# A change to a kernel

A Trainium2 kernel in raw Bass for eight cores. Each change is traced through the code before it is run; then its result is given, and at the end why.

## The reference

~~~python
import jax, jax.numpy as jnp
from jax import lax
D_MODEL = 2048
BATCH = 4
SEQ = 2048
DEPTH = 1
DEC_BATCH = 128
DEC_SEQ = 4
PAST_LEN = 16384
MIX_WIDTH = D_MODEL
C_CONV = MIX_WIDTH // 2
C_POOL = MIX_WIDTH - C_CONV
CONV_HEADS = 8
CONV_HEAD_DIM = C_CONV // CONV_HEADS
CONV_WIDTH = 31
POOL_WINDOWS = (2, 4, 8, 16)
N_POOL_GROUPS = len(POOL_WINDOWS)
POOL_GROUP = C_POOL // N_POOL_GROUPS
MAX_WINDOW = max(POOL_WINDOWS)
D_FF = 4 * D_MODEL
N_META = 16
EPS = 1e-6
def rmsnorm(x, g):
    xf = x.astype(jnp.float32)
    y = xf * lax.rsqrt(jnp.mean(xf * xf, axis=-1, keepdims=True) + EPS)
    return (y * g.astype(jnp.float32)).astype(x.dtype)
def head_layernorm(u, g, b):
    n, t, c = u.shape
    uf = u.astype(jnp.float32).reshape(n, t, CONV_HEADS, CONV_HEAD_DIM)
    mu = jnp.mean(uf, axis=-1, keepdims=True)
    var = jnp.mean(jnp.square(uf - mu), axis=-1, keepdims=True)
    y = ((uf - mu) * lax.rsqrt(var + EPS)).reshape(n, t, c)
    return (y * g.astype(jnp.float32) + b.astype(jnp.float32)).astype(u.dtype)
def depthwise_causal_conv(u_full, w_dw, b_dw):
    c = u_full.shape[-1]
    y = lax.conv_general_dilated(
        u_full, w_dw[:, None, :].astype(u_full.dtype), window_strides=(1,), padding='VALID',
        dimension_numbers=('NWC', 'WIO', 'NWC'), feature_group_count=c)
    return y + b_dw.astype(y.dtype)
def multiscale_pool(hist, xb, pos0, w_pool, pool_scale):
    L = hist.shape[1]
    T = xb.shape[1]
    z = jnp.concatenate([hist, xb], axis=1).astype(jnp.float32)
    csum = jnp.concatenate([jnp.zeros_like(z[:, :1]), jnp.cumsum(z, axis=1)], axis=1)
    pos = jnp.arange(T, dtype=jnp.float32) + pos0
    xf = xb.astype(jnp.float32)
    outs = []
    for gi, w in enumerate(POOL_WINDOWS):
        sl = slice(gi * POOL_GROUP, (gi + 1) * POOL_GROUP)
        s = csum[:, L + 1:L + 1 + T, sl] - csum[:, L + 1 - w:L + 1 - w + T, sl]
        cnt = jnp.minimum(jnp.float32(w), pos + 1.0)
        d = s / cnt[None, :, None] - xf[..., sl]
        outs.append(jnp.einsum('btc,cd->btd', d, w_pool[gi].astype(jnp.float32)))
    y = jnp.concatenate(outs, axis=-1) * pool_scale.astype(jnp.float32)
    return y.astype(xb.dtype)
def mixer(h, conv_hist, pool_hist, pos0, w_in, w_dw, b_dw, ln_g, ln_b, w_pool, pool_scale, w_out):
    proj = jnp.einsum('btd,de->bte', h, w_in)
    a = proj[..., :C_CONV]
    gate = proj[..., C_CONV:2 * C_CONV]
    xb = proj[..., 2 * C_CONV:]
    u = a * jax.nn.sigmoid(gate)
    u_full = jnp.concatenate([conv_hist.astype(u.dtype), u], axis=1)
    c = depthwise_causal_conv(u_full, w_dw, b_dw)
    c = jax.nn.silu(head_layernorm(c, ln_g, ln_b))
    p = multiscale_pool(pool_hist.astype(xb.dtype), xb, pos0, w_pool, pool_scale)
    y = jnp.einsum('bte,ed->btd', jnp.concatenate([c, p], axis=-1), w_out)
    new_conv = u_full[:, -(CONV_WIDTH - 1):]
    new_pool = jnp.concatenate([pool_hist.astype(xb.dtype), xb], axis=1)[:, -(MAX_WINDOW - 1):]
    return y, new_conv, new_pool
def sq_relu_mlp(h, w_up, w_down):
    a = jax.nn.relu(jnp.einsum('btd,df->btf', h, w_up))
    return jnp.einsum('btf,fd->btd', a * a, w_down)
def setup_inputs(seed: int = 0) -> dict:
    key = jax.random.key(seed)
    ks = jax.random.split(key, 20)
    f32 = jnp.float32
    n = lambda k, s, sc: jax.random.normal(k, s, f32) * sc
    return {
        "x_prompt": n(ks[0], (BATCH, SEQ, D_MODEL), 1.0),
        "x_sample": n(ks[1], (DEC_BATCH, DEC_SEQ, D_MODEL), 1.0),
        "state_conv": n(ks[2], (DEPTH, DEC_BATCH, CONV_WIDTH - 1, C_CONV), 0.5),
        "state_pool": n(ks[3], (DEPTH, DEC_BATCH, MAX_WINDOW - 1, C_POOL), 1.0),
        "meta_tokens": n(ks[4], (N_META, D_MODEL), 1.0),
        "norm_mix_g": 1.0 + n(ks[5], (DEPTH, D_MODEL), 0.02),
        "w_in": n(ks[6], (DEPTH, D_MODEL, 2 * C_CONV + C_POOL), D_MODEL ** -0.5),
        "w_dw": n(ks[7], (DEPTH, CONV_WIDTH, C_CONV), CONV_WIDTH ** -0.5),
        "b_dw": n(ks[8], (DEPTH, C_CONV), 0.02),
        "conv_ln_g": 1.0 + n(ks[9], (DEPTH, C_CONV), 0.02),
        "conv_ln_b": n(ks[10], (DEPTH, C_CONV), 0.02),
        "w_pool": n(ks[11], (DEPTH, N_POOL_GROUPS, POOL_GROUP, POOL_GROUP), POOL_GROUP ** -0.5),
        "pool_scale": 1.0 + n(ks[12], (DEPTH, C_POOL), 0.1),
        "w_out": n(ks[13], (DEPTH, C_CONV + C_POOL, D_MODEL), (C_CONV + C_POOL) ** -0.5),
        "norm_ffn_g": 1.0 + n(ks[14], (DEPTH, D_MODEL), 0.02),
        "w_up": n(ks[15], (DEPTH, D_MODEL, D_FF), D_MODEL ** -0.5),
        "w_down": n(ks[16], (DEPTH, D_FF, D_MODEL), D_FF ** -0.5),
        "final_norm_g": 1.0 + n(ks[17], (D_MODEL,), 0.02),
    }
def reference(x_prompt, x_sample, state_conv, state_pool, meta_tokens, norm_mix_g, w_in, w_dw, b_dw,
              conv_ln_g, conv_ln_b, w_pool, pool_scale, w_out, norm_ffn_g, w_up, w_down, final_norm_g):
    meta = jnp.broadcast_to(meta_tokens.astype(x_prompt.dtype)[None], (x_prompt.shape[0], N_META, D_MODEL))
    xp = jnp.concatenate([meta, x_prompt], axis=1)
    xs = x_sample
    nb = xp.shape[0]
    zero_conv = jnp.zeros((nb, CONV_WIDTH - 1, C_CONV), xp.dtype)
    zero_pool = jnp.zeros((nb, MAX_WINDOW - 1, C_POOL), xp.dtype)
    conv_p, pool_p, conv_s, pool_s = [], [], [], []
    for l in range(DEPTH):
        wl = (w_in[l], w_dw[l], b_dw[l], conv_ln_g[l], conv_ln_b[l], w_pool[l], pool_scale[l], w_out[l])
        yp, cp, pp = mixer(rmsnorm(xp, norm_mix_g[l]), zero_conv, zero_pool, 0, *wl)
        xp = xp + yp
        xp = xp + sq_relu_mlp(rmsnorm(xp, norm_ffn_g[l]), w_up[l], w_down[l])
        ys, cs, ps = mixer(rmsnorm(xs, norm_mix_g[l]), state_conv[l], state_pool[l], PAST_LEN, *wl)
        xs = xs + ys
        xs = xs + sq_relu_mlp(rmsnorm(xs, norm_ffn_g[l]), w_up[l], w_down[l])
        conv_p.append(cp); pool_p.append(pp); conv_s.append(cs); pool_s.append(ps)
    y_prompt = rmsnorm(xp, final_norm_g)[:, N_META:]
    y_sample = rmsnorm(xs, final_norm_g)
    new_conv_prompt = jnp.stack(conv_p, axis=0)
    new_pool_prompt = jnp.stack(pool_p, axis=0)
    new_conv_sample = jnp.stack(conv_s, axis=0)
    new_pool_sample = jnp.stack(pool_s, axis=0)
    return (y_prompt, y_sample, new_conv_prompt, new_pool_prompt, new_conv_sample, new_pool_sample)
~~~

## The kernel

This version passes the check below. Parts that the changes do not touch are left out, as marked.

~~~python
import contextlib
import numpy as np
import concourse.bass as bass
import concourse.mybir as mybir
from concourse.bass_utils import run_bass_kernel_spmd
F32 = mybir.dt.float32
BF16 = mybir.dt.bfloat16
AF = mybir.ActivationFunctionType
ALU = mybir.AluOpType
D = 2048
NPR = 1024
NH = 30
NS = 64
NSEQ = 16
PC = NH + NPR
NCOL = PC + NS
NTOK = NPR + NS
CC = 1024
DFF = 8192
EPS = 1e-6
WINDOWS = (2, 4, 8, 16)
UW = 1608
RW = 1600
XW = PC + NSEQ * 19
NR = 9
ARENA_BYTES = 212800
def bc(ap, dims):
    return bass.AP(ap.tensor, ap.offset, [list(ap.ap[0])] + [list(d) for d in dims])
TB = [(0, 512), (512, 512), (1024, 94)]
TBK = [(0, 512), (512, 512), (1024, 64)]
NG, GF = 4, 16
CA, CB0, CC0 = (448, 640), (0, 320), (320, 128)
PASS_A = [(960, 128), (448, 512)]
ROWS_C = [(0, 4), (4, 4), (8, 4), (12, 3), (15, 1)]
NLATE = 7
def up_blocks(g, f):
    return (1, 2, 0) if (g, f) == (NG - 1, GF - 1) else (0, 1, 2)
FIRST = [("g", 0), ("g", 1), ("a", 0), ("a", 1)]
MAIN = [("g", 2), ("x", 6), ("cv", 0), ("a", 2), ("ln", 0), ("g", 3), ("cv", 1), ("a", 3), ("ln", 1), ("x", 5), ("cv", 2),
# ... lines 40 to 42 left out
CHUNKS = FIRST + [("x", 7)] + [it for it in MAIN if it[0] in "gax"]
ROW = {"a": 0, "g": CC, "x": 2 * CC}
GATE_FIRST = [(0, 0), (0, 2), (0, 1), (1, 0), (1, 2), (1, 1)]
GATE_ORDER = GATE_FIRST + [(j, tb) for j in range(2, 8) for tb in range(3)]
JOIN, SUM0, SUM2 = 5, 1, 7
def build():
    nc = bass.Bass("TRN2", target_bir_lowering=False)
    dr = lambda n, s, k="ExternalInput": nc.dram_tensor(n, s, F32, kind=k).ap()
    xs0_d = dr("xs0", [8, 128, 1024])
    xs1_d = dr("xs1", [8, 128, 1024])
    xs2_d = dr("xs2", [128, 16 * 94])
    xr_d = dr("xr", [4, 128, 4 * NTOK])
    wq_d = dr("w_first", [4, 128, D])
# ... lines 56 to 73 left out
    with contextlib.ExitStack() as st:
        arena = st.enter_context(nc.sbuf_tensor("arena", [128, ARENA_BYTES // 4], F32))
        psum = st.enter_context(nc.psum_tensor("psum", [128, 8, 512], F32))
        sem = lambda n: st.enter_context(nc.semaphore(n))
        def view(off, dtype, nelem):
            nb = nelem * (4 if dtype == F32 else 2)
            assert off % 4 == 0 and nb % 4 == 0 and off + nb <= ARENA_BYTES, (off, nb)
            v = arena[:, off // 4:(off + nb) // 4]
            return v if dtype == F32 else v.bitcast(dtype)
        cur = [0]
        def alloc(nbytes):
            o = cur[0]
            cur[0] += (nbytes + 31) // 32 * 32
            return o
# ... lines 88 to 92 left out
        o_ring = alloc(NR * 4096)
# ... lines 94 to 107 left out
        GV = view(o_gv, F32, 48).rearrange("p (k c) -> p k c", k=3)
        PRM = view(o_prm, F32, 32).rearrange("p (j k) -> p j k", j=8)
        TAP = view(o_tap, F32, 256).rearrange("p (j k) -> p j k", j=8)
        I32 = view(o_i32, F32, 32)
        EPSC = view(o_eps, F32, 1)
        WP = view(o_wp, BF16, 2048).rearrange("p (g k d) -> p g k d", g=4, k=2)
        RSB = view(o_rs, F32, NCOL)
        UFP = view(o_ufp, F32, 752).rearrange("p (j t) -> p j t", j=8)
        XFP = view(o_xfp, F32, 752).rearrange("p (j t) -> p j t", j=8)
        RING = [view(o_ring + s * 4096, BF16, D) for s in range(NR)]
        WQ = view(o_ring, BF16, 4 * D).rearrange("p (n q e) -> p n q e", n=4, q=4)
        W16 = [r.rearrange("p (c e) -> p c e", c=16) for r in RING]
        WL = [view(o_ht + i * 4096, BF16, D) for i in range(NLATE)]
        WL16 = [r.rearrange("p (c e) -> p c e", c=16) for r in WL]
        HT = view(o_ht, BF16, 16 * NCOL).rearrange("p (c t) -> p c t", c=16)
        H2T = view(o_ht, BF16, 16 * NTOK).rearrange("p (c t) -> p c t", c=16)
        HC = view(o_hc, BF16, 16 * NTOK).rearrange("p (c t) -> p c t", c=16)
        AT = view(o_hc, BF16, 16 * NTOK).rearrange("p (c t) -> p c t", c=16)
        XS0 = view(o_hc, F32, 16 * 512).rearrange("p (c t) -> p c t", c=16)
        XS1 = view(o_p, F32, 16 * 512).rearrange("p (c t) -> p c t", c=16)
        XS2 = view(o_z, F32, 16 * 94).rearrange("p (c t) -> p c t", c=16)
        SQP = [view(o_z + 6016 + s * 4096, F32, 1024) for s in range(2)]
        SQ2 = view(o_z + 6016 + 8192, F32, 16 * 94)
        ACCP = [view(o_z + 20224 + s * 4096, F32, 1024) for s in range(2)]
        ACC2 = view(o_z + 28416, F32, 94)
        AF2 = [view(o_hc + s * NCOL * 4, F32, NCOL) for s in range(2)]
        XB = [view(o_p + s * XW * 4, F32, XW) for s in range(2)]
        SAB = [view(o_p + (2 + s) * XW * 4, F32, XW) for s in range(2)]
        PD = [view(o_p + 4 * XW * 4 + s * XW * 2, BF16, XW) for s in range(4)]
        U = [view(o_u + s * UW * 2, BF16, UW) for s in range(3)]
        R0 = [view(o_z + q * RW * 2, BF16, RW) for q in range(4)]
        R1 = [view(o_hc + 6 * NTOK * 2 + q * RW * 2, BF16, RW) for q in range(4)]
        RBUF = [R1 if j in (1, 3, 5) else R0 for j in range(8)]
        RPREV = (None, None, 0, 1, 2, 3, 4, 6)
        RSEM = [int(j in (1, 3, 5)) for j in range(8)]
        RNUM = (1, 1, 2, 2, 3, 3, 4, 5)
        C32 = [view(o_c32 + s * NTOK * 4, F32, NTOK) for s in range(2)]
        V = view(o_v, F32, NTOK)
        CB = view(o_cb, BF16, NTOK)
        CSQ = view(o_cb + NTOK * 2, BF16, NTOK)
        WT = [view(o_wt + s * 2048, BF16, 1024).rearrange("p (q k m) -> p q k m", q=4, k=8) for s in range(2)]
        SIG = [view(o_sig + s * NCOL * 4, F32, NCOL) for s in range(2)]
        X1 = [view(o_p + d * NTOK * 4, F32, NTOK) for d in range(8)] + [view(o_z + d * NTOK * 4, F32, NTOK) for d in range(8)]
        X1Q = [view(o_p, F32, 4 * NTOK), view(o_p + 16 * NTOK, F32, 4 * NTOK), view(o_z, F32, 4 * NTOK), view(o_z + 16 * NTOK, F32, 4 * NTOK)]
        RR = [view(o_z + 8 * NTOK * 4 + s * 2048, F32, 512) for s in range(3)]
        SQL = [view(o_z + 8 * NTOK * 4 + s * 2560, F32, 640) for s in range(2)]
        ACC = view(o_z + 8 * NTOK * 4 + 3 * 2048, F32, NTOK)
        ACC4 = ACC[:, 512:1024]
        def bank(b, n=512):
            return psum[:, b, 0:n]
# ... lines 158 to 160 left out
        OPEN_UNITS, LATER = 15, (4, 5, 6, 0, 7, 3, 1, 2)
        def unit(name, engine, b=None, reads=1):
            n = len(reader_of)
            if b is None:
                b = LATER[(n - OPEN_UNITS) % 8]
            units[name] = n
            count[engine] += reads
            reader_of.append((engine, count[engine]))
            RANK[name] = count[engine]
            BANK[name], PREV[name] = b, last_in[b]
            last_in[b] = reader_of[-1]
# ... lines 172 to 183 left out
        for tb, b in enumerate((3, 1, 2)):
# ... lines 185 to 198 left out
        WO_ORDER = [(d, tb) for d in range(14) for tb in range(3)] + [(d, tb) for tb in range(3) for d in (14, 15)]
        for d, tb in WO_ORDER:
# ... lines 201 to 223 left out
        def done(name):
            return units[name] + 1
        LAST = [max(done((kind, j, tb)) for tb in range(3)) for kind, j in CHUNKS]
        LAST += [done(("wo", d, 2)) for d in range(16)]
        for g in range(NG):
            LAST += [done(("up", g, f, up_blocks(g, f)[2])) for f in range(GF)]
            if g < NG - 1:
                LAST += [done(("dn", g, d, 2)) for d in range(16)]
        BLK_WO, BLK_UP = 24, 40
        HTD, SQN, ACN = {}, {}, {}
        for tb in range(2):
            for p in range(8):
                late = 9 if tb else p >= 5
                HTD[(tb, p)] = SQN[(tb, p)] = p + 1 + late
                ACN[(tb, p)] = p + (11 if tb else 4 * (p >= 4))
        SQN[2], ACN[2] = 6, 7
        GI = {jt: n + 1 for n, jt in enumerate(GATE_ORDER)}
        RSI = {}
        for k in range(3):
# ... lines 243 to 246 left out
        s_unit = sem("unit_done")
        s_read = {"act": sem("act_read_bank"), "dve": sem("dve_read_bank")}
        s_w = [sem("w_in%d" % i) for i in range(NR)]
        s_wl = [sem("w_late_in%d" % i) for i in range(NLATE)]
        s_wq = [sem("w_first_in%d" % i) for i in range(4)]
        s_x0 = [sem("x0_in%d" % i) for i in range(8)]
        s_x1 = [sem("x1_in%d" % i) for i in range(8)]
        s_x2 = sem("x2_in")
# ... lines 255 to 260 left out
        s_sq, s_acc = sem("square"), sem("sum_step")
        s_hta, s_htd = sem("ht_act"), sem("ht_dve")
# ... lines 263 to 271 left out
        def sync_program():
            eng = nc.sync
            eng.dma_start(out=GV, in_=gv_d.rearrange("p (k c) -> p k c", k=3)).then_inc(s_gv, 16)
            for i in range(8):
                eng.dma_start(out=XS0[:, 2 * i:2 * i + 2, :], in_=xs0_d[i].rearrange("p (c t) -> p c t", c=2)).then_inc(s_x0[i], 16)
                if i == 3:
                    eng.dma_start(out=XS2, in_=xs2_d.rearrange("p (c t) -> p c t", c=16)).then_inc(s_x2, 16)
                    eng.wait_ge(s_wq[0], 16)
            eng.wait_ge(s_wq[2], 16)
            for i in range(8):
                eng.dma_start(out=XS1[:, 2 * i:2 * i + 2, :], in_=xs1_d[i].rearrange("p (c t) -> p c t", c=2)).then_inc(s_x1[i], 16)
            eng.dma_start(out=PRM, in_=prm_d.rearrange("p (j k) -> p j k", j=8)).then_inc(s_par, 16)
            eng.dma_start(out=TAP, in_=tap_d.rearrange("p (j k) -> p j k", j=8)).then_inc(s_par, 16)
            eng.dma_start(out=I32, in_=i32_d).then_inc(s_par, 16)
            def load_xhist(k):
                if k == 0:
                    eng.wait_ge(s_acc, ACN[(1, 7)])
                    eng.wait_ge(s_hta, 16)
                if k >= 2:
                    eng.wait_ge(s_pool, k - 1)
                eng.dma_start(out=XB[k % 2][:, PC:XW], in_=xph_d[7 - k]).then_inc(s_xh[k % 2], 16)
            def load_r(j):
                eng.wait_ge(s_read["dve"], max(RANK[("a", j, tb)] for tb in range(3)))
                eng.wait_ge(s_u, j + 1)
                if RPREV[j] is not None:
                    eng.wait_ge(s_unit, done(("cv", RPREV[j], 2)))
                for q in range(4):
                    eng.dma_start(out=RBUF[j][q], in_=bc(U[j % 3][32 * q:32 * q + 32, :], [[2, 4], [1, RW]])).then_inc(s_r[RSEM[j]], 16)
# ... lines 300 to 337 left out
        def gpsimd_program():
            eng = nc.gpsimd
            def load_w(b):
                if b < BLK_WO:
                    src = win_d[b - 4]
                elif b < BLK_UP:
                    src = wout_d[b - BLK_WO]
                else:
                    g, i = divmod(b - BLK_UP, 32)
                    src = wup_d[16 * g + i] if i < 16 else wdn_d[16 * g + i - 16]
                if b >= NR:
                    eng.wait_ge(s_unit, LAST[b - NR])
                eng.dma_start(out=RING[b % NR], in_=src).then_inc(s_w[b % NR], 16)
            def load_hist(j):
                if j >= 3:
                    eng.wait_ge(s_r[RSEM[j - 3]], 64 * RNUM[j - 3])
                eng.dma_start(out=U[j % 3][:, PC:PC + NSEQ * 34], in_=uch_d[j]).then_inc(s_hist[j % 3], 16)
            def sig_times_rs(j, tb):
                c0, n = TB[tb]
                eng.wait_ge(s_sig, GI[(j, tb)])
                eng.tensor_tensor(out=SIG[j % 2][:, c0:c0 + n], in0=SIG[j % 2][:, c0:c0 + n], in1=RSB[:, c0:c0 + n], op=ALU.mult
                                  ).then_inc(s_sgr, 1)
            for q in range(4):
                eng.dma_start(out=WQ[:, :, q, :], in_=wq_d[q].rearrange("p (n e) -> p n e", n=4)).then_inc(s_wq[q], 16)
            eng.memset(onesf, 1.0).then_inc(s_const, 1)
            eng.memset(onesb, 1.0 / 128.0).then_inc(s_const, 1)
            eng.memset(EPSC, EPS).then_inc(s_const, 1)
# ... lines 365 to 393 left out
        def tensor_program():
            eng = nc.tensor
            def begin(name):
                if PREV[name]:
                    engine, rank = PREV[name]
                    eng.wait_ge(s_read[engine], rank)
                return BANK[name]
            def weights(b):
                eng.wait_ge(s_w[b % NR], 16 * (b // NR + (b % NR >= 4)))
                return b % NR
            def proj(name, slot, tb):
                c0, n = TB[tb]
                b = begin(name)
                for c in range(16):
                    ins = eng.matmul(bank(b, n), W16[slot][:, c, :], HT[:, c, c0:c0 + n], start=(c == 0), stop=(c == 15))
                ins.then_inc(s_unit, 1)
            def sum_squares(k, tb, src, steps):
                c0, n = (TBK if k else TB)[tb]
                b = begin(("ss", k, tb))
                eng.wait_ge(s_acc, steps)
                eng.matmul(bank(b, n), onesf, src[:, c0:c0 + n], start=True, stop=True).then_inc(s_unit, 1)
            def sum_pairs(tb):
                b = begin(("ss", 0, tb))
                eng.wait_ge(s_acc, ACN[(tb, 7)])
                eng.matmul(bank(b), onesf, ACCP[tb][:, 0:512], start=True, stop=False)
                eng.matmul(bank(b), onesf, ACCP[tb][:, 512:1024], start=False, stop=True).then_inc(s_unit, 1)
            def scaled(tb, c):
                if c % 2 == 0:
                    eng.wait_ge(s_hta, 8 * tb + c // 2 + 1)
                else:
                    eng.wait_ge(s_htd, HTD[(tb, c // 2)])
            eng.wait_ge(s_const, 6)
            for c in range(16):
                if c % 4 == 0:
                    eng.wait_ge(s_wq[c // 4], 16)
                scaled(0, c)
                for n, (kind, j) in enumerate(FIRST):
                    b = begin((kind, j, 0))
                    ins = eng.matmul(bank(b), W16[n][:, c, :], HT[:, c, 0:512], start=(c == 0), stop=(c == 15))
                    if c == 15:
                        ins.then_inc(s_unit, 1)
            for c in range(16):
                scaled(1, c)
                for n, (kind, j) in enumerate(FIRST):
                    if n == 3 and c < JOIN:
                        continue
                    b = begin((kind, j, 1)) if c == (JOIN if n == 3 else 0) else BANK[(kind, j, 1)]
                    for k in range(JOIN + 1) if n == 3 and c == JOIN else (c,):
                        ins = eng.matmul(bank(b), W16[n][:, k, :], HT[:, k, 512:1024], start=(k == 0), stop=(k == 15))
                    if c == 15:
                        ins.then_inc(s_unit, 1)
                if c == SUM0:
                    sum_pairs(0)
                if c == SUM2:
                    b = begin(("ss", 0, 2))
                    eng.wait_ge(s_acc, ACN[2])
                    eng.matmul(bank(b, 94), onesf, ACC2, start=True, stop=True).then_inc(s_unit, 1)
                    b = begin("four")
                    for n in range(4):
                        for k in range(16):
                            ins = eng.matmul(bank(b)[:, 94 * n:94 * n + 94], W16[n][:, k, :], HT[:, k, 1024:NCOL], start=(k == 0),
                                             stop=(k == 15))
                    ins.then_inc(s_unit, 1)
            slot = weights(4)
            b = begin(("x", 7, 0))
            for c in range(16):
                ins = eng.matmul(bank(b), W16[slot][:, c, :], HT[:, c, 0:512], start=(c == 0), stop=(c == 15))
                if c == 7:
                    sum_pairs(1)
            ins.then_inc(s_unit, 1)
            proj(("x", 7, 1), slot, 1)
            proj(("x", 7, 2), slot, 2)
            def conv(j):
                eng.wait_ge(s_wt, j + 1)
                eng.wait_ge(s_r[RSEM[j]], 64 * RNUM[j])
                for tb, (c0, n) in enumerate(TBK):
                    b = begin(("cv", j, tb))
                    for k in range(8):
                        o = c0 + 8 * (k // 2) + k % 2
                        for q in range(4):
# ... lines 474 to 479 left out
                            ins = eng.matmul(dst, WT[j % 2][:, q, k, :], rhs, start=(k == 0), stop=(k == 7))
                    ins.then_inc(s_unit, 1)
            def layer_norm(j):
                eng.wait_ge(s_cb, 6 * j + 6)
                for tb, (c0, n) in enumerate(TBK):
                    b = begin(("mu", j, tb))
                    eng.matmul(bank(b, n), onesb, CB[:, c0:c0 + n], start=True, stop=True).then_inc(s_unit, 1)
                    b = begin(("e2", j, tb))
                    eng.matmul(bank(b, n), onesb, CSQ[:, c0:c0 + n], start=True, stop=True).then_inc(s_unit, 1)
            def pool_mm(gi):
                eng.wait_ge(s_wp, 16)
                eng.wait_ge(s_pool, 8 - 2 * gi)
                for tb, (c0, n) in enumerate(TBK):
                    for oc in range(2):
                        b = begin(("pm", gi, oc, tb))
                        for kc in range(2):
# ... lines 496 to 501 left out
                            ins = eng.matmul(out, WP[:, gi, kc, oc * 128:(oc + 1) * 128], rhs, start=(kc == 0), stop=(kc == 1))
                        ins.then_inc(s_unit, 1)
            def out_part(d, tb, slot, chunks, first, last):
                c0, n = TBK[tb]
                b = begin(("wo", d, tb)) if first else BANK[("wo", d, tb)]
                for c in chunks:
                    ins = eng.matmul(bank(b, n), W16[slot][:, c, :], HC[:, c, c0:c0 + n], start=(first and c == chunks[0]),
                                     stop=(last and c == chunks[-1]))
                if last:
                    ins.then_inc(s_unit, 1)
            most = [0, 1, 2, 3, 4, 5, 6] + list(range(10, 16))
            n = 5
# ... lines 514 to 562 left out
            def last_block(d):
                i = d - (16 - NLATE)
                if i < 0:
                    return W16[weights(BLK_UP + 32 * (NG - 1) + 16 + d)]
                eng.wait_ge(s_wl[i], 16)
                return WL16[i]
            def last_down(out, wd, c0, n):
                for f in range(16):
                    ins = eng.matmul(out, wd[:, f, :], AT[:, f, c0:c0 + n], start=(f == 0), stop=(f == 15))
                return ins
            def last_squares(k, c0, n, steps):
                b = begin(("ss", 2, k))
                eng.wait_ge(s_acc, steps)
                eng.matmul(bank(b, n), onesf, ACC[:, c0:c0 + n], start=True, stop=True).then_inc(s_unit, 1)
# ... lines 577 to 592 left out
            def rows_c(q):
                d0, nd = ROWS_C[q]
                b = begin(("dc", q))
                for i in range(nd):
                    ins = last_down(bank(b)[:, n * i:n * i + n], last_block(d0 + i), c0, n)
                    if q == 0 and i == 1:
                        last_squares(0, *CB0, ACC_B)
                ins.then_inc(s_unit, 1)
# ... lines 601 to 605 left out
            for i in range(4):
                eng.matmul(bank(b, n), onesf, ACC4[:, n * i:n * i + n], start=(i == 0), stop=False)
            eng.wait_ge(s_sq, SQ_LAST[("c", 3)])
            for i in range(3):
                eng.matmul(bank(b, n), onesf, SQL[1][:, n * i:n * i + n], start=False, stop=False)
            eng.wait_ge(s_sq, SQ_LAST[("c", 4)])
            eng.matmul(bank(b, n), onesf, SQL[0][:, 0:n], start=False, stop=True).then_inc(s_unit, 1)
        ACC_STEP, SQ_STEP = {}, {}
        na, ns = 18, 17
        for d, tb in WO_ORDER:
# ... lines 616 to 620 left out
        SQ_LAST, ACC_LAST = {}, {}
# ... lines 622 to 628 left out
        ACC_A, ACC_B, ACC_C = ACC_LAST[("a", 15)], ACC_LAST[("b", 15)], ACC_LAST[("c", 2)]
        def scalar_program():
            eng = nc.scalar
            def got(name):
                eng.wait_ge(s_unit, done(name))
                return BANK[name]
            def rsqrt_row(k, tb):
                c0, n = (TBK if k else TB)[tb]
                i = RSI[(k, tb)]
                b = got(("ss", k, tb))
                eng.activation(out=RSB[:, c0:c0 + n], in_=bank(b, n), func=AF.Ln, scale=1.0 / D, bias=EPSC).then_inc(s_read["act"], 1)
                eng.wait_ge(s_read["act"], RANK[("ss", k, tb)])
                eng.activation(out=RSB[:, c0:c0 + n], in_=RSB[:, c0:c0 + n], func=AF.Exp, scale=-0.5).then_inc(s_rs, 1)
            def prepare(tb, p):
                src = (XS0, XS1)[tb]
                eng.wait_ge((s_x0, s_x1)[tb][p], 16)
                eng.activation(out=HT[:, 2 * p, 512 * tb:512 * tb + 512], in_=src[:, 2 * p, :], func=AF.Identity,
                               scale=GV[:, 0, 2 * p:2 * p + 1]).then_inc(s_hta, 1)
                if p >= 3:
                    eng.wait_ge(s_acc, ACN[(tb, p - 2)])
                elif p >= 1 and tb == 1:
                    eng.wait_ge(s_acc, ACN[(0, 7)])
                dst = SQP[p % 2] if p else ACCP[tb]
                eng.activation(out=dst, in_=src[:, 2 * p:2 * p + 2, :].rearrange("p c t -> p (c t)"), func=AF.Square
                               ).then_inc(s_sq, 1)
            def sigmoid(j, tb):
                c0, n = TB[tb]
                eng.wait_ge(s_read["dve"], RANK[("g", j, tb)])
                eng.activation(out=SIG[j % 2][:, c0:c0 + n], in_=SIG[j % 2][:, c0:c0 + n], func=AF.Sigmoid).then_inc(s_sig, 1)
            tables = lambda name: eng.preload_act_table_set(name)
            LOGEXP, SIGM = "natural_log_exp_and_others", "sigmoid_and_others"
            tables(LOGEXP)
            eng.wait_ge(s_gv, 16)
            eng.wait_ge(s_const, 3)
            for p in range(8):
                prepare(0, p)
                if p == 4:
                    eng.wait_ge(s_x2, 16)
                    eng.activation(out=SQ2.rearrange("p (c t) -> p c t", c=16), in_=XS2, func=AF.Square).then_inc(s_sq, 1)
            for p in range(8):
                prepare(1, p)
                if p == 1:
                    rsqrt_row(0, 0)
                if p == 5:
                    rsqrt_row(0, 2)
            rsqrt_row(0, 1)
            tables(SIGM)
# ... lines 676 to 678 left out
            def conv_out(j):
                bias = PRM[:, j, 0:1]
                if j >= 2:
                    eng.wait_ge(s_ct, j - 1)
                if j >= 1:
                    eng.wait_ge(s_unit, done(("e2", j - 1, 2)))
                for tb, (c0, n) in enumerate(TBK):
                    b = got(("cv", j, tb))
                    eng.activation(out=CB[:, c0:c0 + n], in_=bank(b, n), func=AF.Identity, bias=bias).then_inc(s_cb, 1)
                    eng.activation(out=CSQ[:, c0:c0 + n], in_=bank(b, n), func=AF.Square, bias=bias).then_inc(s_cb, 1)
                    eng.activation(out=C32[j % 2][:, c0:c0 + n], in_=bank(b, n), func=AF.Identity, bias=bias
                                   ).then_inc(s_read["act"], 1)
            def norm_stats(j):
                if j >= 1:
                    eng.wait_ge(s_ct, j)
                for tb, (c0, n) in enumerate(TBK):
                    b = got(("mu", j, tb))
                    eng.activation(out=V[:, c0:c0 + n], in_=bank(b, n), func=AF.Square).then_inc(s_m2, 1)
                tables(LOGEXP)
                eng.wait_ge(s_read["dve"], RANK[("e2", j, 2)])
                eng.activation(out=V, in_=V, func=AF.Ln, bias=EPSC).then_inc(s_lv, 1)
                eng.wait_ge(s_lv, j + 1)
                eng.activation(out=V, in_=V, func=AF.Exp, scale=-0.5).then_inc(s_rstd, 1)
                tables(SIGM)
            def silu_gate(j):
                eng.wait_ge(s_z, j + 1)
                eng.activation(out=V, in_=C32[j % 2], func=AF.Sigmoid, bias=PRM[:, j, 2:3]).then_inc(s_sg, 1)
            due = None
            for kind, j in MAIN:
# ... lines 708 to 728 left out
            def square(k, d, tb):
                c0, n = TBK[tb]
                i = SQ_STEP[(k, d, tb)]
                if d == 0:
                    dst = ACC[:, c0:c0 + n]
                else:
                    dst = RR[i % 3][:, 0:n]
                    if i > 20:
                        eng.wait_ge(s_acc, ACC_BEFORE[i - 3])
                eng.activation(out=dst, in_=X1[d][:, c0:c0 + n], func=AF.Square).then_inc(s_sq, 1)
            ACC_BEFORE = {i: ACC_STEP[key] for key, i in SQ_STEP.items()}
# ... lines 740 to 754 left out
            def last_rsqrt(k, c0, n):
                b = got(("ss", 2, k))
                eng.activation(out=RSB[:, c0:c0 + n], in_=bank(b, n), func=AF.Ln, scale=1.0 / D, bias=EPSC).then_inc(s_read["act"], 1)
                eng.wait_ge(s_read["act"], RANK[("ss", 2, k)])
                eng.activation(out=RSB[:, c0:c0 + n], in_=RSB[:, c0:c0 + n], func=AF.Exp, scale=-0.5).then_inc(s_rs, 1)
            def last_square(k, i, src, dst):
                if i >= 3:
                    eng.wait_ge(s_acc, ACC_LAST[(k, i - 2)])
                eng.activation(out=dst, in_=src, func=AF.Square).then_inc(s_sq, 1)
            eng.wait_ge(s_at, 192)
            for d in range(16):
# ... lines 766 to 778 left out
            def times_g(d0, nd):
                for d in range(d0, d0 + nd):
                    eng.activation(out=X1[d][:, c0:c0 + n], in_=X1[d][:, c0:c0 + n], func=AF.Identity, scale=GV[:, 2, d:d + 1]
                                   ).then_inc(s_yg, 1)
            for q, (d0, nd) in enumerate(ROWS_C):
# ... lines 784 to 789 left out
                if q < 3:
                    eng.wait_ge(s_sq, SQ_LAST[("c", q)])
                    times_g(d0, nd)
            last_rsqrt(3, c0, n)
            eng.wait_ge(s_sq, SQ_LAST[("c", 4)])
            times_g(12, 4)
        def vector_program():
            eng = nc.vector
            def got(name):
                eng.wait_ge(s_unit, done(name))
                return BANK[name]
            acc_n = [0]
            def add_square(dst, src, i):
                eng.wait_ge(s_sq, i)
                if acc_n[0]:
                    eng.wait_ge(s_acc, acc_n[0])
                eng.tensor_tensor(out=dst, in0=dst, in1=src, op=ALU.add).then_inc(s_acc, 1)
                acc_n[0] += 1
            def prepare(tb, p):
                src = (XS0, XS1)[tb]
                eng.wait_ge((s_x0, s_x1)[tb][p], 16)
                eng.tensor_scalar(out=HT[:, 2 * p + 1, 512 * tb:512 * tb + 512], in0=src[:, 2 * p + 1, :],
                                  scalar1=GV[:, 0, 2 * p + 1:2 * p + 2], scalar2=None, op0=ALU.mult).then_inc(s_htd, 1)
                for i in ([p - 1] if p >= 2 else []) + ([7] if p == 7 else []):
                    add_square(ACCP[tb], SQP[i % 2], SQN[(tb, i)])
            def prepare_last():
                eng.wait_ge(s_x2, 16)
                eng.tensor_tensor(out=HT[:, :, 1024:NCOL], in0=XS2, in1=bc(GV[:, 0, :], [[1, 16], [0, 94]]), op=ALU.mult
                                  ).then_inc(s_htd, 1)
                for h in (8, 4, 2, 1):
                    eng.wait_ge(s_sq, SQN[2])
                    eng.wait_ge(s_acc, acc_n[0])
                    dst = SQ2[:, 0:94 * h] if h > 1 else ACC2
                    eng.tensor_tensor(out=dst, in0=SQ2[:, 0:94 * h], in1=SQ2[:, 94 * h:188 * h], op=ALU.add).then_inc(s_acc, 1)
                    acc_n[0] += 1
            def columns(name, n):
                off = 94 * FIRST.index(name[:2]) if name[:2] in FIRST and name[2] == 2 else 0
                return psum[:, got(name), off:off + n]
            def gate(j, tb):
                c0, n = TB[tb]
                src = columns(("g", j, tb), n)
                eng.wait_ge(s_rs, RSI[(0, tb)])
                if j in (2, 3):
                    eng.wait_ge(s_gl, 3 * (j - 1))
                elif j >= 4:
                    eng.wait_ge(s_read["dve"], RANK[("a", j - 2, tb)])
                eng.tensor_tensor(out=SIG[j % 2][:, c0:c0 + n], in0=src, in1=RSB[:, c0:c0 + n], op=ALU.mult
                                  ).then_inc(s_read["dve"], 1)
            def scale_a(j, tb):
                c0, n = TB[tb]
                src = columns(("a", j, tb), n)
                eng.wait_ge(s_rs, RSI[(0, tb)])
                eng.tensor_tensor(out=AF2[j][:, c0:c0 + n], in0=src, in1=RSB[:, c0:c0 + n], op=ALU.mult).then_inc(s_read["dve"], 1)
            def first_glu(j):
                for i, tb in enumerate((0, 2, 1)):
                    c0, n = TB[tb]
                    eng.wait_ge(s_sig, GI[(j, tb)])
                    eng.wait_ge(s_read["dve"], RANK[("a", j, tb)])
                    dst = U[j][:, c0:c0 + n] if tb < 2 else UFP[:, j, :]
                    eng.tensor_tensor(out=dst, in0=AF2[j][:, c0:c0 + n], in1=SIG[j][:, c0:c0 + n], op=ALU.mult).then_inc(s_gl, 1)
                eng.wait_ge(s_gl, 3 * j + 2)
                eng.tensor_copy(U[j][:, 1024:PC], UFP[:, j, 0:30])
                eng.wait_ge(s_hist[j], 16)
                eng.tensor_copy(bc(U[j][:, PC + 30:], [[34, NSEQ], [1, 4]]),
                                UFP[:, j, 30:94].rearrange("p (s t) -> p s t", s=NSEQ)).then_inc(s_u, 1)
# ... lines 855 to 871 left out
            def pool_in(j, tb):
                c0, n = TB[tb]
                k = 7 - j
                b = got(("x", j, tb))
                if k >= 2:
                    eng.wait_ge(s_pool, k - 1)
                if tb < 2:
                    eng.tensor_tensor(out=XB[k % 2][:, c0:c0 + n], in0=bank(b, n), in1=RSB[:, c0:c0 + n], op=ALU.mult
                                      ).then_inc(s_read["dve"], 1)
                else:
                    eng.tensor_tensor(out=XFP[:, j, :], in0=bank(b, 94), in1=RSB[:, 1024:NCOL], op=ALU.mult
                                      ).then_inc(s_read["dve"], 1)
                    eng.wait_ge(s_read["dve"], RANK[("x", j, 2)])
                    eng.tensor_copy(XB[k % 2][:, 1024:PC], XFP[:, j, 0:30])
                    eng.wait_ge(s_xh[k % 2], 16 * (k // 2 + 1))
                    eng.tensor_copy(bc(XB[k % 2][:, PC + 15:], [[19, NSEQ], [1, 4]]),
                                    XFP[:, j, 30:94].rearrange("p (s t) -> p s t", s=NSEQ)).then_inc(s_xb, 1)
# ... lines 889 to 910 left out
            def taps(j):
                if j >= 2:
                    eng.wait_ge(s_unit, done(("cv", j - 2, 2)))
                eng.tensor_tensor(out=WT[j % 2].rearrange("p q k m -> p (q k) m"), in0=bc(I32, [[0, 32], [1, 32]]),
                                  in1=bc(TAP[:, j, :], [[1, 32], [0, 32]]), op=ALU.mult).then_inc(s_wt, 1)
            def centre(j):
                for tb, (c0, n) in enumerate(TBK):
                    be = got(("e2", j, tb))
                    bm = BANK[("mu", j, tb)]
                    eng.wait_ge(s_m2, 3 * j + tb + 1)
                    eng.wait_ge(s_read["act"], RANK[("cv", j, tb)])
                    eng.tensor_tensor(out=C32[j % 2][:, c0:c0 + n], in0=C32[j % 2][:, c0:c0 + n], in1=bank(bm, n), op=ALU.subtract
                                      ).then_inc(s_read["dve"], 1)
                    eng.tensor_tensor(out=V[:, c0:c0 + n], in0=bank(be, n), in1=V[:, c0:c0 + n], op=ALU.subtract
                                      ).then_inc(s_read["dve"], 1)
            def normalise(j):
                eng.wait_ge(s_rstd, j + 1)
                eng.wait_ge(s_read["dve"], RANK[("e2", j, 2)])
                eng.scalar_tensor_tensor(out=C32[j % 2], in0=C32[j % 2], scalar=PRM[:, j, 1:2], in1=V, op0=ALU.mult, op1=ALU.mult
                                         ).then_inc(s_z, 1)
            def silu(j):
                eng.wait_ge(s_sg, j + 1)
                eng.scalar_tensor_tensor(out=HC[:, j, :], in0=C32[j % 2], scalar=PRM[:, j, 2:3], in1=V, op0=ALU.add, op1=ALU.mult
                                         ).then_inc(s_ct, 1)
            eng.wait_ge(s_gv, 16)
            for p in range(8):
                prepare(0, p)
                if p == 4:
                    prepare_last()
            for p in range(8):
                prepare(1, p)
                if p == 1:
                    gate(0, 0)
                    gate(1, 0)
                if p == 2:
                    scale_a(0, 0)
                if p == 3:
                    scale_a(1, 0)
                if p == 6:
                    for step in (gate, scale_a):
                        for j in range(2):
                            step(j, 2)
            for step in (gate, scale_a):
                for j in range(2):
                    step(j, 1)
            first_glu(0)
            pool_in(7, 0)
            first_glu(1)
# ... lines 959 to 983 left out
            def mix_add(name, d, tb):
                c0, n = TBK[tb]
                b = got(name)
                eng.tensor_tensor(out=X1[d][:, c0:c0 + n], in0=bank(b, n), in1=X1[d][:, c0:c0 + n], op=ALU.add
                                  ).then_inc(s_read["dve"], 1)
            def take_square(k, d, tb):
                c0, n = TBK[tb]
                if d > 0:
                    i = SQ_STEP[(k, d, tb)]
                    add_square(ACC[:, c0:c0 + n], RR[i % 3][:, 0:n], i)
# ... lines 994 to 1017 left out
            def last_add(name, d, c0, n):
                b = got(name)
                eng.tensor_tensor(out=X1[d][:, c0:c0 + n], in0=bank(b, n), in1=X1[d][:, c0:c0 + n], op=ALU.add
                                  ).then_inc(s_read["dve"], 1)
            def scale_out(d, c0, n, rs, name):
                eng.wait_ge(s_rs, rs)
                eng.wait_ge(s_sq, SQ_LAST[name])
                eng.scalar_tensor_tensor(out=X1[d][:, c0:c0 + n], in0=X1[d][:, c0:c0 + n], scalar=GV[:, 2, d:d + 1],
                                         in1=RSB[:, c0:c0 + n], op0=ALU.mult, op1=ALU.mult).then_inc(s_y, 1)
# ... lines 1027 to 1068 left out
_NC_CACHE = {}
def kernel(x_prompt, x_sample, state_conv, state_pool, meta_tokens, norm_mix_g, w_in, w_dw, b_dw,
# ... lines 1071 to 1082 left out
    win = cols(f(w_in)[0], 128)
    win = win[[ROW[kind] // 128 + j for kind, j in CHUNKS]]
    wq = f(win[0:4].reshape(4, 128, 4, 512).transpose(2, 1, 0, 3).reshape(4, 128, D))
    win = f(win[4:])
    wout = f(cols(f(w_out)[0], 128))
    wup = f(cols(f(w_up)[0], 128))
    wdn = f(f(w_down)[0].reshape(4, 16, 128, 16, 128).transpose(0, 3, 2, 1, 4).reshape(64, 128, D))
# ... lines 1090 to 1099 left out
        part = lambda a, k: f(a.reshape(16 // k, k, 128, a.shape[2]).transpose(0, 2, 1, 3).reshape(16 // k, 128, k * a.shape[2]))
# ... lines 1101 to 1139 left out
~~~

## The check

Each version is built for the chip and then run in the instruction-level simulator with its race detector on. The run must end, and the outputs must be finite and agree with the reference within bounds. A version can fail by a data race, a semaphore race, a deadlock, NaN or inf, wrong values, a read of memory that it has not written, or a refusal by the build. The simulator fills memory that was never written with NaN and refuses most reads of bytes that still belong to an earlier tile.

## Change 1, to the kernel above

~~~diff
--- before.py
+++ after.py
@@ -44,7 +44,7 @@
 ROW = {"a": 0, "g": CC, "x": 2 * CC}
 GATE_FIRST = [(0, 0), (0, 2), (0, 1), (1, 0), (1, 2), (1, 1)]
 GATE_ORDER = GATE_FIRST + [(j, tb) for j in range(2, 8) for tb in range(3)]
-JOIN, SUM0, SUM2 = 5, 1, 7
+JOIN, SUM0, SUM2 = 5, 1, 11
 def build():
     nc = bass.Bass("TRN2", target_bir_lowering=False)
     dr = lambda n, s, k="ExternalInput": nc.dram_tensor(n, s, F32, kind=k).ap()
@@ -115,7 +115,12 @@
         UFP = view(o_ufp, F32, 752).rearrange("p (j t) -> p j t", j=8)
         XFP = view(o_xfp, F32, 752).rearrange("p (j t) -> p j t", j=8)
         RING = [view(o_ring + s * 4096, BF16, D) for s in range(NR)]
-        WQ = view(o_ring, BF16, 4 * D).rearrange("p (n q e) -> p n q e", n=4, q=4)
+        WQ = [r.rearrange("p (n c e) -> p n c e", n=4, c=4) for r in RING[0:3]]
+        WQ += [RING[3][:, 1024 * h:1024 * h + 1024].rearrange("p (n c e) -> p n c e", n=4, c=2) for h in range(2)]
+        WFIRST = [(c // 4, c % 4) if c < 12 else (3 + (c - 12) // 2, c % 2) for c in range(16)]
+        def first_weights(n, c):
+            part, k = WFIRST[c]
+            return WQ[part][:, n, k, :]
         W16 = [r.rearrange("p (c e) -> p c e", c=16) for r in RING]
         WL = [view(o_ht + i * 4096, BF16, D) for i in range(NLATE)]
         WL16 = [r.rearrange("p (c e) -> p c e", c=16) for r in WL]
@@ -224,6 +229,7 @@
         def done(name):
             return units[name] + 1
         LAST = [max(done((kind, j, tb)) for tb in range(3)) for kind, j in CHUNKS]
+        LAST[0:4] = [max(LAST[0:4])] * 4
         LAST += [done(("wo", d, 2)) for d in range(16)]
         for g in range(NG):
             LAST += [done(("up", g, f, up_blocks(g, f)[2])) for f in range(GF)]
@@ -231,12 +237,12 @@
                 LAST += [done(("dn", g, d, 2)) for d in range(16)]
         BLK_WO, BLK_UP = 24, 40
         HTD, SQN, ACN = {}, {}, {}
-        for tb in range(2):
-            for p in range(8):
-                late = 9 if tb else p >= 5
-                HTD[(tb, p)] = SQN[(tb, p)] = p + 1 + late
-                ACN[(tb, p)] = p + (11 if tb else 4 * (p >= 4))
-        SQN[2], ACN[2] = 6, 7
+        for p in range(8):
+            HTD[(0, p)], SQN[(0, p)], ACN[(0, p)] = p + 1, p + 1, p
+            HTD[(1, p)] = p + 9 + (p >= 3)
+            SQN[(1, p)] = p + 9 + (p >= 4)
+            ACN[(1, p)] = p + 7 + 4 * (p >= 4)
+        HTD[2], SQN[2], ACN[2] = 12, 13, 14
         GI = {jt: n + 1 for n, jt in enumerate(GATE_ORDER)}
         RSI = {}
         for k in range(3):
@@ -248,7 +254,7 @@
         s_read = {"act": sem("act_read_bank"), "dve": sem("dve_read_bank")}
         s_w = [sem("w_in%d" % i) for i in range(NR)]
         s_wl = [sem("w_late_in%d" % i) for i in range(NLATE)]
-        s_wq = [sem("w_first_in%d" % i) for i in range(4)]
+        s_wq = [sem("w_first_in%d" % i) for i in range(5)]
         s_x0 = [sem("x0_in%d" % i) for i in range(8)]
         s_x1 = [sem("x1_in%d" % i) for i in range(8)]
         s_x2 = sem("x2_in")
@@ -274,12 +280,11 @@
             eng.dma_start(out=GV, in_=gv_d.rearrange("p (k c) -> p k c", k=3)).then_inc(s_gv, 16)
             for i in range(8):
                 eng.dma_start(out=XS0[:, 2 * i:2 * i + 2, :], in_=xs0_d[i].rearrange("p (c t) -> p c t", c=2)).then_inc(s_x0[i], 16)
-                if i == 3:
-                    eng.dma_start(out=XS2, in_=xs2_d.rearrange("p (c t) -> p c t", c=16)).then_inc(s_x2, 16)
-                    eng.wait_ge(s_wq[0], 16)
             eng.wait_ge(s_wq[2], 16)
             for i in range(8):
                 eng.dma_start(out=XS1[:, 2 * i:2 * i + 2, :], in_=xs1_d[i].rearrange("p (c t) -> p c t", c=2)).then_inc(s_x1[i], 16)
+                if i == 1:
+                    eng.dma_start(out=XS2, in_=xs2_d.rearrange("p (c t) -> p c t", c=16)).then_inc(s_x2, 16)
             eng.dma_start(out=PRM, in_=prm_d.rearrange("p (j k) -> p j k", j=8)).then_inc(s_par, 16)
             eng.dma_start(out=TAP, in_=tap_d.rearrange("p (j k) -> p j k", j=8)).then_inc(s_par, 16)
             eng.dma_start(out=I32, in_=i32_d).then_inc(s_par, 16)
@@ -346,7 +351,7 @@
                     g, i = divmod(b - BLK_UP, 32)
                     src = wup_d[16 * g + i] if i < 16 else wdn_d[16 * g + i - 16]
                 if b >= NR:
-                    eng.wait_ge(s_unit, LAST[b - NR])
+                    eng.wait_ge(s_unit, LAST[b - (6 if b < BLK_UP else NR)])
                 eng.dma_start(out=RING[b % NR], in_=src).then_inc(s_w[b % NR], 16)
             def load_hist(j):
                 if j >= 3:
@@ -357,8 +362,10 @@
                 eng.wait_ge(s_sig, GI[(j, tb)])
                 eng.tensor_tensor(out=SIG[j % 2][:, c0:c0 + n], in0=SIG[j % 2][:, c0:c0 + n], in1=RSB[:, c0:c0 + n], op=ALU.mult
                                   ).then_inc(s_sgr, 1)
-            for q in range(4):
-                eng.dma_start(out=WQ[:, :, q, :], in_=wq_d[q].rearrange("p (n e) -> p n e", n=4)).then_inc(s_wq[q], 16)
+            for q in range(5):
+                dst = RING[q] if q < 3 else RING[3][:, 1024 * (q - 3):1024 * (q - 2)]
+                src = wq_d[q] if q < 3 else wq_d[3, :, 1024 * (q - 3):1024 * (q - 2)]
+                eng.dma_start(out=dst, in_=src).then_inc(s_wq[q], 16)
             eng.memset(onesf, 1.0).then_inc(s_const, 1)
             eng.memset(onesb, 1.0 / 128.0).then_inc(s_const, 1)
             eng.memset(EPSC, EPS).then_inc(s_const, 1)
@@ -424,12 +431,12 @@
                     eng.wait_ge(s_htd, HTD[(tb, c // 2)])
             eng.wait_ge(s_const, 6)
             for c in range(16):
-                if c % 4 == 0:
-                    eng.wait_ge(s_wq[c // 4], 16)
+                if WFIRST[c][1] == 0:
+                    eng.wait_ge(s_wq[WFIRST[c][0]], 16)
                 scaled(0, c)
                 for n, (kind, j) in enumerate(FIRST):
                     b = begin((kind, j, 0))
-                    ins = eng.matmul(bank(b), W16[n][:, c, :], HT[:, c, 0:512], start=(c == 0), stop=(c == 15))
+                    ins = eng.matmul(bank(b), first_weights(n, c), HT[:, c, 0:512], start=(c == 0), stop=(c == 15))
                     if c == 15:
                         ins.then_inc(s_unit, 1)
             for c in range(16):
@@ -439,7 +446,7 @@
                         continue
                     b = begin((kind, j, 1)) if c == (JOIN if n == 3 else 0) else BANK[(kind, j, 1)]
                     for k in range(JOIN + 1) if n == 3 and c == JOIN else (c,):
-                        ins = eng.matmul(bank(b), W16[n][:, k, :], HT[:, k, 512:1024], start=(k == 0), stop=(k == 15))
+                        ins = eng.matmul(bank(b), first_weights(n, k), HT[:, k, 512:1024], start=(k == 0), stop=(k == 15))
                     if c == 15:
                         ins.then_inc(s_unit, 1)
                 if c == SUM0:
@@ -448,10 +455,11 @@
                     b = begin(("ss", 0, 2))
                     eng.wait_ge(s_acc, ACN[2])
                     eng.matmul(bank(b, 94), onesf, ACC2, start=True, stop=True).then_inc(s_unit, 1)
+                    eng.wait_ge(s_htd, HTD[2])
                     b = begin("four")
                     for n in range(4):
                         for k in range(16):
-                            ins = eng.matmul(bank(b)[:, 94 * n:94 * n + 94], W16[n][:, k, :], HT[:, k, 1024:NCOL], start=(k == 0),
+                            ins = eng.matmul(bank(b)[:, 94 * n:94 * n + 94], first_weights(n, k), HT[:, k, 1024:NCOL], start=(k == 0),
                                              stop=(k == 15))
                     ins.then_inc(s_unit, 1)
             slot = weights(4)
@@ -662,14 +670,14 @@
             eng.wait_ge(s_const, 3)
             for p in range(8):
                 prepare(0, p)
-                if p == 4:
-                    eng.wait_ge(s_x2, 16)
-                    eng.activation(out=SQ2.rearrange("p (c t) -> p c t", c=16), in_=XS2, func=AF.Square).then_inc(s_sq, 1)
             for p in range(8):
                 prepare(1, p)
                 if p == 1:
                     rsqrt_row(0, 0)
-                if p == 5:
+                if p == 3:
+                    eng.wait_ge(s_x2, 16)
+                    eng.activation(out=SQ2.rearrange("p (c t) -> p c t", c=16), in_=XS2, func=AF.Square).then_inc(s_sq, 1)
+                if p == 6:
                     rsqrt_row(0, 2)
             rsqrt_row(0, 1)
             tables(SIGM)
@@ -812,10 +820,11 @@
                                   scalar1=GV[:, 0, 2 * p + 1:2 * p + 2], scalar2=None, op0=ALU.mult).then_inc(s_htd, 1)
                 for i in ([p - 1] if p >= 2 else []) + ([7] if p == 7 else []):
                     add_square(ACCP[tb], SQP[i % 2], SQN[(tb, i)])
-            def prepare_last():
+            def scale_last():
                 eng.wait_ge(s_x2, 16)
                 eng.tensor_tensor(out=HT[:, :, 1024:NCOL], in0=XS2, in1=bc(GV[:, 0, :], [[1, 16], [0, 94]]), op=ALU.mult
                                   ).then_inc(s_htd, 1)
+            def sum_last():
                 for h in (8, 4, 2, 1):
                     eng.wait_ge(s_sq, SQN[2])
                     eng.wait_ge(s_acc, acc_n[0])
@@ -935,24 +944,23 @@
             eng.wait_ge(s_gv, 16)
             for p in range(8):
                 prepare(0, p)
-                if p == 4:
-                    prepare_last()
             for p in range(8):
                 prepare(1, p)
                 if p == 1:
                     gate(0, 0)
                     gate(1, 0)
                 if p == 2:
+                    scale_last()
+                if p == 3:
                     scale_a(0, 0)
-                if p == 3:
+                if p == 4:
+                    sum_last()
+                if p == 5:
                     scale_a(1, 0)
-                if p == 6:
-                    for step in (gate, scale_a):
-                        for j in range(2):
-                            step(j, 2)
-            for step in (gate, scale_a):
-                for j in range(2):
-                    step(j, 1)
+            for tb in (2, 1):
+                for step in (gate, scale_a):
+                    for j in range(2):
+                        step(j, tb)
             first_glu(0)
             pool_in(7, 0)
             first_glu(1)
~~~

### Trace

1. The hunks, in order.
 - `SUM2` goes 7 to 11: PE position of `("ss",0,2)` and `"four"`.
 - `WQ` becomes five views of `RING[0..3]`, read through `first_weights`.
 - `LAST[0:4]` become their maximum.
 - `HTD`, `SQN` and `ACN` get new numbers.
 - `s_wq` has five semaphores.
 - The sync queue moves the XS2 load after `XS1` piece 1 and drops `wait_ge(s_wq[0], 16)`.
 - `load_w` waits on `LAST[b-6]` for b < 40.
 - The first-weight DMAs become five.
 - PE waits and operands follow, plus a wait on `HTD[2]`.
 - ACT moves the SQ2 square after `prepare(1,3)` and `rsqrt_row(0,2)` after p = 6.
 - DVE splits `prepare_last` and reorders its calls.

2. `SUM2` and unit order. Completions count on `s_unit` in PE order. The old order was four FIRST tb0 units, `ss00` at c=1, `ss02` and `four` at c=7, then FIRST tb1 at c=15. With 11 the pair still falls between c=1 and c=15, so every `done()` number holds.

3. Bank reader ranks. Printed DVE bank reads stay in the order gates tb0, `scale_a` tb0, gates tb2, `scale_a` tb2, gates tb1, `scale_a` tb1. ACT reads stay `ss00`, `ss02`, `ss01`. The ranks are therefore unchanged. The bank table itself is partly left out.

4. Counters on `s_htd`. `prepare(0,p)` gives 1..8 and `prepare(1,0..2)` gives 9, 10, 11. `scale_last` at p==2 gives 12, and `prepare(1,3)` gives 13. The formula gives 3+9+1 = 13, and p=7 gives 17. `HTD[2]`=12 agrees.

5. Counters on `s_sq`. tb 0 gives 1..8, `prepare(1,0..3)` 9..12, the SQ2 square 13, and `prepare(1,4)` 14 = 4+9+1. The last is 17, which equals `ns = 17`.

6. Counters on `s_acc`. tb 0 adds give 1..7. For tb 1, i=1 at p=2 gives 8, i=2 gives 9, and i=3 at p=4 gives 10. `sum_last` follows with 11..14, and i=4 at p=5 gives 15 = 4+7+4. The end is 18 = `na`, and `ACN[2]`=14 agrees.

7. Can ACT overwrite a square too soon? `prepare(1,3)` writes `SQP[1]` after `ACN[(1,1)]` = 8, the add that read it. `prepare(1,6)` writes `SQP[0]` after 15, the add of i=4. Both reuses are ordered.

8. XS2 and HT columns 1024 on. ACT and DVE each wait `s_x2` 16 before reading XS2. SQ2 is summed only after `SQN[2]`=13. PE's `four` reads those HT columns after `wait_ge(s_htd, HTD[2])`. R0 later overlays XS2 and SQP; `load_r(0)` waits `s_u`, which DVE raises after `scale_last`, `sum_last` (it waited s_sq 13) and the final add (s_sq 17). No access there is left unordered.

9. Could the new order close a cycle? DVE's `gate(0,0)` at p==1 needs `rsqrt_row(0,0)`, which needs PE's `ss00` at c=1: chunks 16 and 17 of the scaling (s_hta 9, s_htd 9) and s_acc 7, all issued earlier. ACT's `rsqrt_row(0,2)` after p==6 needs PE at c=11, which asks s_hta 14 (c=10), s_htd `HTD[(1,5)]`=15 and s_acc 14. ACT has issued p=6 and DVE reaches those counts without `ss02`. c=14 asks ACT's p=7, which comes after that rsqrt and does not feed it. These chains advance. Sync's dropped `s_wq[0]` wait only paced loads; its `s_wq[2]` wait is met by a DMA with no wait in front.

10. `load_w`. Slot b%9 was last held by block b-9. For b=9, `LAST[3]` is the maximum of the four FIRST entries, which covers all four, parts of which each of slots 0..3 holds. b=13 waits `LAST[7]`, later than `LAST[4]`; b=39 waits `LAST[33]`, which is `wo` 13, later than `LAST[30]`. Overwrites are therefore covered. Whether the longer wait stalls a `sig_times_rs` behind it on the Pool queue depends on left-out lines of `gpsimd_program`; nothing printed shows a cycle.

11. Waits on first weights. `WFIRST` gives c=0 (0,0), c=4 (1,0), c=8 (2,0), c=12 (3,0), c=14 (4,0), c=15 (4,1). PE waits s_wq 0..4 at c=0, 4, 8, 12, 14, each before first use. The halves of `RING[3]` are 1024 bf16 each, 2048 bytes, and together fill the 4096-byte slot. Every byte read has been written. The DMAs cast F32 to BF16 on Pool, which the Trainium skill's DMA page allows only for SWDGE, and this queue is SWDGE.

12. Do the bytes match the view? The unchanged host line is `win[0:4].reshape(4, 128, 4, 512).transpose(2, 1, 0, 3).reshape(4, 128, D)`. A row of `wq_d[q]` is thus block n, then 512 values, being four chunks of 128: offset 512n + 128(c%4) + e. For q < 3 the view `(n c e)` with n=4, c=4 reads 512n + 128k, which matches.

13. The split quarter. DMA q=3 copies `wq_d[3, :, 0:1024]`: block 0 chunks 12..15 and block 1 chunks 12..15. DMA q=4 copies 1024:2048: blocks 2 and 3, chunks 12..15. The view for each half is n=4, c=2, so it reads offset 256n + 128k. By hand:
 - n=0, c=12: half 0, offset 0, block 0 chunk 12, right.
 - n=0, c=14: half 1, offset 0, block 2 chunk 12, wrong.
 - n=1, c=12: half 0, offset 256, block 0 chunk 14, wrong.
 - n=3, c=15: half 1, offset 896, block 3 chunk 15, right.
 - n=2, c=13: half 0, offset 640, block 1 chunk 13, wrong.
 The view wants the host to put chunks 12, 13 of all four blocks first and 14, 15 after.

14. Could an unseen line reorder the data? The old kernel consumed `wq_d[q]` as `p (n e)` with n=4, e=512, which fixes the array's layout as n-major with 512 per block. The diff touches no host line and the DMA copies straight. The mismatch stands.

15. Size of the error. With FIRST = g0, g1, a0, a1, most of the chunk 12..15 weights for these four come from another block or chunk, in all three column blocks through `first_weights`. A quarter of the 2048-long contraction is mostly unrelated weights, so `a` and `gate` for channels 0..255 are badly off. Those feed `new_conv_prompt`, `new_conv_sample` and, through the mixer, both y outputs. Values remain finite.

16. Weighing. The counters, buffer reuse and ordering close in the printed lines. The longer Pool wait is the one unseen possibility for a hang. The layout mismatch of the fourth quarter is certain on every schedule. Forecast: the build and run should end, and the comparison with the reference should fail by wrong values.

Verdict before the run: it gives wrong values (chance of passing: 3 in 100).

### Result

The version gave wrong values.

~~~text
output 0 (4, 2048, 2048): relative error 1.202e-01 (under 2e-2 is asked for); farthest at (2, 1828, 1482): 2.44813871383667 for 1.6955451965332031
output 1 (128, 4, 2048): relative error 3.821e-02 (under 2e-2 is asked for); farthest at (60, 3, 948): -1.1145713329315186 for -0.8585211038589478
output 2 (1, 4, 30, 1024): relative error 3.237e-01 (under 2e-2 is asked for); farthest at (0, 0, 7, 200): -0.3310631513595581 for -2.285433053970337
output 3 (1, 4, 15, 1024): relative error 2.357e-03 (under 2e-2 is asked for); farthest at (0, 1, 12, 419): 0.28309720754623413 for 0.2727135121822357
output 4 (1, 128, 30, 1024): relative error 1.268e-01 (under 2e-2 is asked for); farthest at (0, 10, 26, 87): -1.745064616203308 for 1.2350553274154663
output 5 (1, 128, 15, 1024): relative error 1.211e-03 (under 2e-2 is asked for); farthest at (0, 39, 13, 106): -0.09529809653759003 for -0.10613572597503662
~~~

## Trying a fix

Step 13 found this fault. Outputs 2 and 4 fail at 3.237e-01 and 1.268e-01, farthest at channels 200 and 87, both below 256; pool outputs 3 and 5 pass. The source of DMAs 3 and 4 must pick two chunks from every block, as `first_weights` expects.

~~~diff
--- before.py
+++ after.py
@@ -364,6 +364,9 @@
                                   ).then_inc(s_sgr, 1)
             for q in range(5):
-                dst = RING[q] if q < 3 else RING[3][:, 1024 * (q - 3):1024 * (q - 2)]
-                src = wq_d[q] if q < 3 else wq_d[3, :, 1024 * (q - 3):1024 * (q - 2)]
+                if q < 3:
+                    dst, src = RING[q], wq_d[q]
+                else:
+                    dst = RING[3][:, 1024 * (q - 3):1024 * (q - 2)].rearrange("p (n e) -> p n e", n=4)
+                    src = wq_d[3].rearrange("p (n h e) -> p n h e", n=4, h=2)[:, :, q - 3, :]
                 eng.dma_start(out=dst, in_=src).then_inc(s_wq[q], 16)
             eng.memset(onesf, 1.0).then_inc(s_const, 1)
~~~

The source offset becomes 512n + 256h + 128k + e, which is block n, chunk 12 + 2h + k. It lands at 256n + 128k + e of half h, exactly where `first_weights` reads. Sizes, slots, queue and semaphores stay the same, so the early chunk order survives. The new risk is a stepped DRAM source with runs of 256 elements, a form close to the old first-weight DMA. The failed run ended without a race or hang, so a hidden second fault is unlikely. Chance of passing: 95 in 100.

The patched version passed the check.

The run confirms the patch: it cures the fault without changing a wait, a count or a slot, and gives up no part of the change. The source of the last two DMAs now steps between blocks in runs of 256 values; permuting the quarter on the host at `wq = f(...)` would serve as well. The patched version passed in the simulator and was not run on a chip.

## Why change 1 failed

The rule comes from the code: host packing, the slice each DMA takes and the view that reads it must agree on the place of every block and chunk, and a semaphore count cannot show that they do. Before the change each DMA wrote 512 values per block through `WQ[:, :, q, :]`, so every `W16[n]` held its sixteen chunks in order. A chip would multiply the same wrong weights.

The trace in hindsight. The forecast was right, and step 13 decided it, with step 12 showing the first three quarters sound. Recounted, the five offsets of step 13 hold, and its 1024-value halves match the DMA slices.

The counters recount too: `s_htd` 12 for `scale_last`, `s_sq` 13 and 17, `s_acc` 14 and 18. One detail is false: step 10 names `LAST[33]` as `wo` 13. The 24 chunk entries come first, so `LAST[33]` is `wo` 9 and `LAST[30]` is `wo` 6; the wait is still the later one, so the conclusion of that step stands.

Step 10 left open a stall behind the longer Pool wait, resting on left-out lines of `gpsimd_program`; both runs ended, and the patched version keeps that wait. Step 14 inferred that no unseen line reorders the data. The patched version bears this out: it reads `wq_d[3]` as block-major, with no host line changed, and passes. Step 3 relied on a partly unseen bank table; the passing run supports it.

To carry over. When a change splits a packed weight load into smaller DMAs with new views, compute the source offset and the view offset of one element of every block, for each piece, against the host's packing order. One block alone can mislead: here block 0 agrees in the first half and block 3 in the second.
